# A change to a kernel

A Trainium2 kernel in raw Bass. Each change is traced through the code before it is run; then its result is given, and at the end why.

## The inputs

From the reference program:

~~~python
D_MODEL = 1024
BATCH = 1
SEQ = 256
DEPTH = 2
N_A_LAYERS = DEPTH // 2
N_B_LAYERS = DEPTH - N_A_LAYERS
LRU_WIDTH = D_MODEL * 3 // 2
LRU_BLOCKS = 16
LRU_BLOCK_W = LRU_WIDTH // LRU_BLOCKS
CONV_WIDTH = 4
LRU_C = 8.0
N_Q_HEADS = 16
N_KV_HEADS = 2
GROUP = N_Q_HEADS // N_KV_HEADS
HEAD_DIM = 64
ATT_WIDTH = N_Q_HEADS * HEAD_DIM
WINDOW = 128
BLOCK = 128
EPS = 1e-6
DEPTH_2 = 1
N_HEADS_MOBA = 8
N_HEADS_SB = 8
D_MOBA = N_HEADS_MOBA * HEAD_DIM
D_SB = N_HEADS_SB * HEAD_DIM
MOBA_BLOCK = 256
MOBA_TOP_K = 3
Q_CHUNK = 128
ROPE_THETA = 500000.0
ROPE_DIM = HEAD_DIM // 4
D_FF = 2816
FFN_RES = 0.5
D_IN = 3 * D_MOBA + 3 * D_SB + 2 * D_MODEL
NEG = -1e30
_drawn_inputs = setup_inputs
def setup_inputs(seed=0):
    out = dict(first_inputs(seed))
    for name, value in second_inputs(seed + 1).items():
        if name != "x":
            out[name + "_2"] = value
    return out
def setup_inputs(seed=0):
    import zlib
    import numpy as np
    out = dict(_drawn_inputs(seed))
    spreads = {}
    factors = {'a_norm_g': 5.197,
     'a_gate_r_b': 8.0,
     'a_gate_i_b': 8.0,
     'kv_norm_g': 8.0,
     'k_norm_g': 8.0,
     'b_norm_g': 8.0,
     'q_norm_g': 8.0,
     'sinks': 41.343,
     'ffn1_norm_2': 21.744,
     'mix_norm_2': 21.824,
     'b_gate_2': 200.0,
     'ffn2_norm_2': 23.864}
    for name, (base, spread) in spreads.items():
        noise = np.random.default_rng([zlib.crc32(name.encode()), seed]).standard_normal(out[name].shape)
        drawn = base * np.exp(spread * noise) if base else spread * noise
        out[name] = __import__('jax').numpy.asarray(drawn.astype(out[name].dtype))
    for name, factor in factors.items():
        out[name] = (out[name] * factor).astype(out[name].dtype)
    return out
~~~

## The kernel

This version passes the check below. Parts that the changes do not touch are left out, as marked.

~~~python
from contextlib import ExitStack
import numpy as np
import concourse.bass as bass
from concourse import mybir
F32 = mybir.dt.float32
F32R = mybir.dt.float32r
I32 = mybir.dt.int32
ACT = mybir.ActivationFunctionType
ALU = mybir.AluOpType
P = 128
T = 256
TB = T // P
D = 1024
KD = D // P
LRU = 1536
LT = LRU // P
LB = 96
LG = 4
CONV = 4
LRU_C = 8.0
HD = 64
# ... lines 22 to 24 left out
FT = DFF // P
# ... lines 26 to 38 left out
RING = 4
# ... lines 40 to 45 left out
STOP = 9
# ... lines 47 to 50 left out
CONV_W, CONV_B, BR, BI, LAM = 0, 48, 60, 72, 84
ROWS_A = 96
KV_G, B_G, F1_G, MIX_G, F2_G, FIN_G, B_GATE, K_G, Q_G, FREQ = 0, 8, 16, 24, 32, 40, 48, 64, 65, 66
# ... lines 54 to 59 stand in the diff
    j = np.arange(P)[None, :]
    c[:, IDENT:IDENT + P] = p == j
    same = p // HD == j // HD
    c[:, PERM:PERM + P] = same * (1.0 * ((p % HD == j % HD - 8) & (j % HD < 16) & (j % HD >= 8))
                                  - 1.0 * ((p % HD == j % HD + 8) & (j % HD < 8)))
    c[:, TRI:TRI + P] = p >= j
    c[:, E0:E0 + P] = p == j % HD
    c[:, E1:E1 + P] = p == HD + j % HD
# ... lines 68 to 82 left out
def build(nc, I, out):
    ctx = ExitStack()
    with ctx:
        def sb(name, shape, dt=F32):
            return ctx.enter_context(nc.sbuf_tensor(name, shape, dt))
        def sem(name):
            return ctx.enter_context(nc.semaphore(name))
# ... lines 90 to 96 left out
        arena = sb("arena", [P, 62, T])
        rows_n = sb("rows_n", [KD, P])
        rows_a = sb("rows_a", [ROWS_A, P])
# ... lines 100 to 103 left out
        con = sb("con", [P, N_CONST])
        ones = sb("ones", [P, P])
# ... lines 106 to 117 left out
        std = sb("std", [P, 8])
        rstd = sb("rstd", [P, 8])
# ... lines 120 to 124 left out
        bank = [ctx.enter_context(nc.psum_tensor(f"bank{b}", [P, 512], F32)) for b in range(8)]
        def tiles(t, n=1):
            return arena[:, t:t + n, :].rearrange("p t n -> p (t n)")
        flat = arena[:, :, :].rearrange("p t n -> p (t n)")
        SQ, XNF = 24, 32
        XB, GATE, RR, II, AA = 0, 12, 24, 36, 48
        gate_hi = tiles(AA, 14).rearrange("p (g w n) -> p g w n", g=2, w=2)
        x_in, con_in = sem("x_in"), sem("con_in")
        rows_n_in, rows_a_in, rows_b_in = sem("rows_n_in"), sem("rows_a_in"), sem("rows_b_in")
        pos_in, sink_in, id_in = sem("pos_in"), sem("sink_in"), sem("id_in")
        stage_in = [sem("stage_in0"), sem("stage_in1")]
        gate_in = [sem("gate_in0"), sem("gate_in1")]
        set_done = sem("set_done")
        hi_done, w_done, ring_free = sem("hi_done"), sem("w_done"), sem("ring_free")
        acc_done, x_ready, sq_ready, ms_ready = sem("acc_done"), sem("x_ready"), sem("sq_ready"), sem("ms_ready")
        std_ready, rstd_ready, rb_ready, rb_sb = sem("std_ready"), sem("rstd_ready"), sem("rb_ready"), sem("rb_sb")
        xn_ready, xh_ready, xl_ready = sem("xn_ready"), sem("xh_ready"), sem("xl_ready")
        par_t, par_ready, lam_e, lam_step, lam_ready = (
            sem(n) for n in ("par_t", "par_ready", "lam_e", "lam_step", "lam_ready"))
        conv_b, conv_s, conv_x, xbh, xbl = sem("conv_b"), sem("conv_s"), sem("conv_x"), sem("xbh"), sem("xbl")
        ri_sig = sem("ri_sig")
        lru_a, lru_t, lru_aa, lru_m, lru_s, lru_bx, lru_b, lru_h, lru_silu = (
# ... lines 147 to 152 stand in the diff
        kdup_ps, kdup_ready = sem("kdup_ps"), sem("kdup_ready")
        bias_ready, s_done, s_max, s_neg, p_exp, den_sum, den_inv, p_norm, t_done, t_out, o_done, o_out = (
            sem(n) for n in ("bias_ready", "s_done", "s_max", "s_neg", "p_exp", "den_sum", "den_inv", "p_norm",
                             "t_done", "t_out", "o_done", "o_out"))
        ff_g, ff_u, m_val = sem("ff_g"), sem("ff_u"), sem("m_val")
        silu_b, yb_f, yb_hi, yb_lo = sem("silu_b"), sem("yb_f"), sem("yb_hi"), sem("yb_lo")
        ff_silu, ff_f, ff_hi, ff_lo = sem("ff_silu"), sem("ff_f"), sem("ff_hi"), sem("ff_lo")
        trig_s, trig_r, trig_abs, trig_ready = sem("trig_s"), sem("trig_r"), sem("trig_abs"), sem("trig_ready")
        m_raw, rope_p, rope_a, rope_done = sem("m_raw"), sem("rope_p"), sem("rope_a"), sem("rope_done")
        z_done, z_sb, sb_abs, sb_exp, sb_ln, sp_done, c_done, d_done, w_exp = (
            sem(n) for n in ("z_done", "z_sb", "sb_abs", "sb_exp", "sb_ln", "sp_done", "c_done", "d_done", "w_exp"))
        ym_hi, ym_lo, g_sig = sem("ym_hi"), sem("ym_lo"), sem("g_sig")
        br_done, mg_a, mg_b, mg_f, mg_hi, mg_lo = (
            sem(n) for n in ("br_done", "mg_a", "mg_b", "mg_f", "mg_hi", "mg_lo"))
        fin_t, fin_a, fin_d, out_done = sem("fin_t"), sem("fin_a"), sem("fin_d"), sem("out_done")
# ... lines 168 to 180 left out
            return flat[:, 48 * T + (n % 6) * SC:48 * T + (n % 6 + 1) * SC]
        def stick_sp(n):
# ... lines 183 to 188 stand in the diff
        @block.sync
        def _(sp):
            sp.dma_start(ident, I["constants"][:, IDENT:IDENT + P]).then_inc(id_in, 16)
            sp.dma_start(rows_n[:, :], I["a_norm_g"].rearrange("o (k p) -> (o k) p", p=P)).then_inc(rows_n_in, 16)
            xt = I["x"].rearrange("o (b p) d -> p (o b) d", p=P)
            sp.dma_start(tiles(0, 8).rearrange("p (b d) -> p b d", b=TB), xt).then_inc(x_in, 16)
            def load(chunk, src, first=None):
                if first is not None:
                    sp.wait_ge(w_done, first)
# ... lines 198 to 206 left out
            def stream(chunk, n, view):
# ... lines 208 to 212 left out
                if turns > 1:
                    base = split(chunk + j - 2)
# ... lines 215 to 220 left out
            def pairs(chunk, wa, wb):
                base = split(chunk - 2)
# ... lines 223 to 244 left out
            if STOP < 9:
                sp.wait_ge(x_ready, 4 * (STOP + 1))
# ... lines 247 to 254 left out
        @block.gpsimd
        def _(pool):
# ... lines 257 to 268 stand in the diff
                pool.wait_ge(set_done, 4 + pair)
                for w, name in enumerate(("a_gate_r_w", "a_gate_i_w")):
                    blocks = I[name][0].rearrange("(g b) i j -> b i g j", b=4)
# ... lines 272 to 274 left out
            for first, name, n in ((F1_G, "ffn1_norm_2", KD), (MIX_G, "mix_norm_2", KD), (F2_G, "ffn2_norm_2", KD),
                                   (B_GATE, "b_gate_2", 2 * KD), (B_G, "b_norm_g", KD)):
                pool.dma_start(rows_b[first:first + n, :], I[name].rearrange("o (k p) -> (o k) p", p=P))\
# ... lines 278 to 281 left out
            for h in range(2):
                pool.dma_start(rows_b[K_G:K_G + 1, h * HD:(h + 1) * HD], I["k_norm_g"].rearrange("(o d) -> o d", o=1))\
                    .then_inc(rows_b_in, 16)
                pool.dma_start(rows_b[Q_G:Q_G + 1, h * HD:(h + 1) * HD], I["q_norm_g"]).then_inc(rows_b_in, 16)
            pool.dma_start(rows_b[FREQ:FREQ + 1, :], I["freq"]).then_inc(rows_b_in, 16)
            pool.dma_start(con[:, P:N_CONST], I["constants"][:, P:N_CONST]).then_inc(con_in, 16)
            pool.dma_start(pos[:, :], I["positions_2"].to_broadcast([P, T])).then_inc(pos_in, 16)
            pool.dma_start(sink[:, :], I["sinks"].to_broadcast([P, NQ])).then_inc(sink_in, 16)
# ... lines 290 to 301 left out
            def square_sums(n):
                def plus(a, b, w):
                    pool.tensor_tensor(tiles(SQ + a, w), tiles(SQ + a, w), tiles(SQ + b, w), ALU.add).then_inc(sq_add, 1)
                pool.wait_ge(sq_ready, 4 * n - 2)
                plus(0, 2, 2)
                pool.wait_ge(sq_ready, 4 * n)
                plus(4, 6, 2)
                pool.wait_ge(sq_add, 3 * n - 1)
                plus(0, 4, 2)
                pool.wait_ge(sq_add, 3 * n)
                pool.tensor_tensor(tiles(SQ), tiles(SQ), tiles(SQ + 1), ALU.add).then_inc(sq_sum, 1)
            square_sums(1)
            pool.wait_ge(con_in, 16)
            for h in range(NQ):
# ... lines 316 to 322 stand in the diff
                square_sums(2)
            if STOP >= 4:
# ... lines 325 to 332 stand in the diff
            def passes(dst, slot, c, k, start, stop):
                for n, (w, a) in enumerate(SPLIT):
                    mm = pe.matmul(dst, w[:, slot, c:c + P],
                                   a[:, k, :] if isinstance(k, int) else wide(a[:, bass.ds(k, 1), :]),
                                   start=start and n == 0, stop=stop and n == 2, skip_group_check=True)
                return mm
            def by_token(dst, slot, c, n, k, tb, start, stop):
                for i, (w, a) in enumerate(SPLIT):
                    mm = pe.matmul(dst, a[:, k, tb * P:(tb + 1) * P], w[:, slot, c:c + n],
                                   start=start and i == 0, stop=stop and i == 2, skip_group_check=True)
                return mm
            def col_half(chunk, h, b, first_tile=0, normed=None, ready=None, token=()):
                half = half_of(chunk) + h
                pe.wait_ge(w_done, half + 1 if ready is None else ready)
                for kk in range(4):
                    k = 4 * h + kk
                    if normed is not None:
                        pe.wait_ge(xl_ready, KD * normed + k + 1)
                    if len(token) == 2:
                        for tb in range(TB):
                            mm = by_token(bank[b][:, tb * T:(tb + 1) * T], half % RING, kk * T, T,
                                          first_tile + k, tb, k == 0 and tb == 0, k == KD - 1)
                        continue
                    for m in range(2):
                        if m in token:
                            for tb in range(TB):
                                c = m * T + tb * P
                                mm = by_token(bank[b][:, c:c + P], half % RING, kk * T + m * P, P,
                                              first_tile + k, tb, False, k == KD - 1)
                        else:
                            mm = passes(bank[b][:, m * T:(m + 1) * T], half % RING, kk * T + m * P,
                                        first_tile + k, k == 0 and m == 0, k == KD - 1)
                mm.then_inc(ring_free, 1)
# ... lines 366 to 368 left out
            def row_half(chunk, h, k, acc=(0, 1, 2, 3), first=False, last=None, ready=None):
                half = half_of(chunk) + h
                pe.wait_ge(w_done, half + 1 if ready is None else ready)
                for m in range(KD):
                    mm = passes(bank[acc[m // 2]][:, (m % 2) * T:(m % 2 + 1) * T], half % RING, m * P, k,
                                first and m % 2 == 0, last is not None)
                    if last is not None and m in (1, 3, 5):
                        mm.then_inc(last, 1)
                mm.then_inc(ring_free, 1)
            def mean_squares(n, b):
                pe.wait_ge(sq_sum, n)
                for tb in range(TB):
                    mm = pe.matmul(bank[b][:, tb:tb + 1], tiles(SQ)[:, tb * P:(tb + 1) * P], ones[:, 0:1],
                                   start=True, stop=True)
                mm.then_inc(ms_ready, 1)
            def roots(n, b):
                pe.wait_ge(rstd_ready, n + 1)
                for tb in range(TB):
                    mm = pe.matmul(bank[b][:, tb * P:(tb + 1) * P], n_rstd[:, tb:tb + 1].to_broadcast([P, P]),
# ... lines 388 to 393 stand in the diff
                for tb in range(TB):
                    c = (m % 2) * T + tb * P
# ... lines 396 to 403 stand in the diff
                for w in range(2):
# ... lines 405 to 413 left out
                    for k, m, c in GATE_TILES:
                        q = 3 * w + m
                        done[m] += 1
                        mm = passes(bank[banks[q // 2]][:, (q % 2) * T:(q % 2 + 1) * T], half % RING, c, 8 + 3 * g + k,
                                    done[m] == 1 and q % 2 == 0, done[m] == (2, 3, 2)[m])
                    mm.then_inc(ring_free, 1)
            for c in range(6):
# ... lines 421 to 425 left out
                if c == 0:
                    pe.wait_ge(rows_a_in, 16 * 5)
                    pe.transpose(bank[3][:, 0:ROWS_A], rows_a[:, :], con[0:ROWS_A, IDENT:IDENT + ROWS_A])\
                        .then_inc(par_t, 1)
# ... lines 430 to 433 left out
            pe.wait_ge(conv_x, LT)
            for c in range(6):
# ... lines 436 to 440 left out
                if c == 2:
                    pe.wait_ge(ri_sig, 2 * LG)
                    pe.wait_ge(rows_b_in, 16 * 12)
                    pe.transpose(bank[6][:, 0:ROWS_B], rows_b[:, :], con[0:ROWS_B, IDENT:IDENT + ROWS_B])\
                        .then_inc(par_t, 1)
# ... lines 446 to 452 left out
            def head_squares(n):
                pe.wait_ge(hn_sq, n + 1)
                for c in range(TB if n == 0 else 2 * TB):
                    sq = tiles(49 + 2 * (n % 2), 2)[:, c * P:(c + 1) * P]
                    mm = pe.matmul(bank[7][:, 2 * c:2 * c + 2], sq, con[:, BLK2:BLK2 + 2], start=True, stop=True)
                mm.then_inc(hn_ms, 1)
            def head_roots(n):
                pe.wait_ge(hn_rstd, n + 1)
# ... lines 461 to 469 stand in the diff
                if h == 0 and s >= 2:
                    pe.wait_ge(q_raw, s - 1)
                    if s == 2:
                        pe.wait_ge(v_raw, 2)
                if s == 0:
                    col_half(C_KV, h, 4, first_tile=8, normed=1, token=(1,))
# ... lines 476 to 492 stand in the diff
                                       start=True, stop=True)
                    mm.then_inc(kdup_ps, 1)
            pe.wait_ge(kdup_ready, 1)
            def scores(n, q, k, hrow, t):
                if n < NQ:
                    pe.wait_ge(hn_done, 2 + n // 4)
                if n >= 2:
                    pe.wait_ge(s_max, 2 * (n - 1))
                r = slice(hrow * HD, (hrow + 1) * HD)
# ... lines 502 to 505 left out
            def turn(n):
# ... lines 507 to 510 left out
                for c in range(3):
                    mm = pe.transpose(bank[2 + n % 2][:, c * P:(c + 1) * P], p[:, c * P:(c + 1) * P], ident)
                mm.then_inc(t_done, 1)
# ... lines 514 to 519 left out
            def gated_out(c, h):
                if c == 0 and h == 0:
                    pe.wait_ge(s_max, 2 * NQ)
                    pe.wait_ge(q_raw, 9)
# ... lines 524 to 528 left out
            for r in range(NQ + 5):
# ... lines 530 to 533 left out
                if r >= 5:
                    n = r - 5
                    pe.wait_ge(t_out, n + 1)
                    if n == 0:
                        pe.wait_ge(hn_done, 5)
                    if n % 4 == 0 and n >= 8:
# ... lines 540 to 547 stand in the diff
                for h in range(2):
                    gated_out(c, h)
            if STOP < 3:
                return
            def ffn(n, c_pair, c_down, normed):
                first = n * (FT // 2)
                def pair(j, i=0, normed=None):
                    if j >= 2:
                        pe.wait_ge(ff_u, first + j - 1 + i * 2)
                    for u in range(2):
                        for h in range(2):
# ... lines 559 to 567 stand in the diff
                pair(2)
                with pe.Fori(0, (FT // 2 - 3) // 2) as i:
                    pair(3, i)
                    pair(4, i)
                for c in range(2):
                    pe.wait_ge(ff_lo, first + c + 1)
                    for h in range(2):
                        row_half(c_down + c, h, 8 + 2 * c + h, first=c == 0 and h == 0)
                base = half_of(c_down)
                with pe.Fori(0, 4) as i:
                    for c in range(2):
                        pe.wait_ge(ff_lo, i * 2 + (first + c + 3))
                        for h in range(2):
                            row_half(c_down + c, h, i * 4 + (12 + 2 * c + h), ready=i * 4 + (base + 5 + 2 * c + h))
                pe.wait_ge(ff_lo, first + 11)
# ... lines 583 to 588 left out
            def mix_half(j):
# ... lines 590 to 595 left out
                    else:
                        pe.wait_ge(m_raw, p - before + 1)
# ... lines 598 to 609 stand in the diff
                    pe.matmul(bank[6][:, :], con[:, PERM:PERM + P], tiles(48 + 2 * (n % 2), 2), start=True, stop=True)\
                        .then_inc(rope_p, 1)
# ... lines 612 to 675 left out
            ffn(1, C_F2, C_D2, normed=5)
            if STOP < 6:
                return
            for k in range(KD):
                pe.wait_ge(xn_ready, KD + k + 1)
                for tb in range(TB):
                    c = (k % 4) * P
                    mm = pe.transpose(bank[4 + (k // 4) * 2 + tb][:, c:c + P], tiles(XNF + k)[:, tb * P:(tb + 1) * P],
# ... lines 684 to 690 stand in the diff
                return nc.scalar.activation(out_, in_, func, **kw)
            def hi(n, i=0, step=0):
                if n >= half_of(LIMITS[STOP]):
                    return
                src, landed, count = source(n)
                act.wait_ge(landed, count + i * (16 * step // 4))
                if n >= RING:
                    act.wait_ge(ring_free, n - RING + 1 + i * step)
                f(w_hi[:, n % RING, 0:src.shape[-1]], src, ACT.Copy).then_inc(hi_done, 1)
            def squares(n):
                for b in range(4):
                    act.wait_ge(x_ready, 4 * n + b + 1)
                    f(tiles(SQ + 2 * b, 2), wide(xres[:, 2 * b:2 * b + 2, :]), ACT.Square).then_inc(sq_ready, 1)
            def root(n):
                act.wait_ge(ms_ready, TB + n)
                f(n_std[:, :], bank[2][:, 0:TB], ACT.Sqrt, scale=1.0 / D, bias=eps[:, 0:1])\
# ... lines 707 to 709 left out
            def norm(n, half, sets):
                act.preload_act_table(ACT.Sqrt)
                for h in range(3):
                    hi(half + h)
                for b in range(4):
# ... lines 715 to 726 stand in the diff
                f(tiles(SQ + 4 * tb, 4), tiles(4 * tb, 4), ACT.Square, accum_out=n_ms[:, tb:tb + 1]).then_inc(ms_ready, 1)
            act.wait_ge(ms_ready, 2)
# ... lines 729 to 739 stand in the diff
            act.wait_ge(lam_e, 1)
            f(lam[:, 1, :], lam[:, 0, :], ACT.Exp, scale=-1.0).then_inc(lam_e, 1)
# ... lines 742 to 746 left out
            for n in range(half_of(C_G)):
                hi(n + 4)
# ... lines 749 to 751 left out
                if n in x_end:
                    c = x_end[n]
                    for m in range(2):
                        t = 2 * c + m
                        f(tiles(XB + t), bank[4 + c % 2][:, m * T:(m + 1) * T], ACT.Identity,
                          scale=par_a[:, CONV_W + 3 * LT + t:CONV_W + 3 * LT + t + 1],
                          bias=par_a[:, CONV_B + t:CONV_B + t + 1]).then_inc(conv_b, 1)
# ... lines 759 to 792 left out
            def silu(c):
                if c < 3:
                    act.wait_ge(gate_raw, c + 1)
                    f(tiles(GATE + 2 * c, 2), tiles(GATE + 2 * c, 2), ACT.Silu).then_inc(lru_silu, 1)
                else:
                    act.wait_ge(ring_free, 22 + 2 * c)
                    f(tiles(GATE + 2 * c, 2), bank[4 + c % 2][:, :], ACT.Silu).then_inc(lru_silu, 1)
# ... lines 800 to 821 left out
            def head_square(s):
                act.wait_ge(q_raw, s + 1)
# ... lines 824 to 826 left out
                f(tiles(49 + 2 * (s % 2), w), tiles(t, w), ACT.Square).then_inc(hn_sq, 1)
            def head_root(n):
# ... lines 829 to 845 stand in the diff
            def softmax_exp(n, sinks=None):
                act.wait_ge(s_neg, n + 1)
# ... lines 848 to 851 left out
                if sinks is not None:
# ... lines 853 to 863 left out
            for r in range(NQ + 3):
                if r < NQ:
# ... lines 866 to 881 stand in the diff
            hi(68)
            hi(69)
            if STOP < 3:
                return
            norm(2, half_of(C_F1), [(3, 0)])
            def ffn(n, c_pair, c_down):
# ... lines 888 to 900 stand in the diff
                      tiles(44 + 2 * (j % 2), 2), ACT.Copy).then_inc(ff_hi, 1)
# ... lines 902 to 922 left out
            def mix_values(c):
                act.wait_ge(ring_free, half_of(C_MIX) + 2 * c + 2)
                for tb in range(TB):
                    at = (16 if c < 6 else 20) * T + tb * 512 + (c % 2) * T
                    v = f(flat[:, at:at + T], bank[4 + c % 2][:, tb * T:(tb + 1) * T], ACT.Identity,
                          scale=n_rstd[:, tb:tb + 1])
# ... lines 929 to 931 left out
                f(wide(a_hi[:, 8 + 2 * b:10 + 2 * b, :]), bank[6 + b % 2][:, :], ACT.Copy).then_inc(ym_hi, 1)
# ... lines 933 to 939 stand in the diff
            for j in range(12):
# ... lines 941 to 953 left out
            for r in range(NH + 5):
                if r < NH:
# ... lines 956 to 962 left out
                    f(stick_ln(r), stick_ln(r), ACT.Ln, bias=ones[:, 0:1]).then_inc(sb_ln, 1)
# ... lines 964 to 1002 left out
        def _(dve):
            def lo(n, i=0, step=0):
                if n >= half_of(LIMITS[STOP]):
                    return
                src, _, _ = source(n)
                w = src.shape[-1]
                dve.wait_ge(hi_done, n + 1 + i * step)
                dve.tensor_tensor(w_lo[:, n % RING, 0:w], src, w_hi[:, n % RING, 0:w].bitcast(F32), ALU.subtract)\
                    .then_inc(w_done, 1)
# ... lines 1012 to 1018 left out
            def add(n, b, scale=1.0):
                if n and b == 3:
                    dve.wait_ge(ring_free, half_of(NEXT[n]))
                else:
                    dve.wait_ge(acc_done, (3 * n + 1 if n else 0) + b + 1)
                x, acc = wide(xres[:, 2 * b:2 * b + 2, :]), bank[(0, 1, 4, 5)[b] if n == 2 else b]
                if n == 0:
                    dve.tensor_copy(x, acc[:, :]).then_inc(x_ready, 1)
                else:
                    dve.scalar_tensor_tensor(x, acc[:, :], scale, x, ALU.mult, ALU.add).then_inc(x_ready, 1)
            def residual(n, scale=1.0):
                for b in range(4):
                    add(n, b, scale)
            def root_inv(n):
                dve.wait_ge(std_ready, n + 1)
                dve.reciprocal(n_rstd[:, :], n_std[:, :]).then_inc(rstd_ready, 1)
            def gained_lo(s, dst, k):
                dve.wait_ge(xh_ready, KD * s + k + 1)
# ... lines 1037 to 1055 left out
            def rooted(t, b, scale=1.0):
                y = tiles(t, 2).rearrange("p (t n) -> p t n", t=2)
                x = bank[b][:, :].rearrange("p (t n) -> p t n", t=2)
                by = spread[:, :].unsqueeze(1).to_broadcast([P, 2, T])
                if scale == 1.0:
# ... lines 1061 to 1069 stand in the diff
            dve.wait_ge(rb_ready, 1)
            for k in range(KD + 1):
                if k < KD:
                    dve.scalar_tensor_tensor(tiles(XNF + k), xres[:, k, :], GAINS[0][:, k:k + 1], bank[6][:, 0:T],
                                             ALU.mult, ALU.mult).then_inc(xn_ready, 1)
# ... lines 1075 to 1080 stand in the diff
            dve.tensor_copy(par_a[:, :], bank[3][:, 0:ROWS_A]).then_inc(par_ready, 1)
            steps = [0]
# ... lines 1083 to 1088 left out
            lam_op(dve.tensor_scalar(den, e, 2.0, 1.0, ALU.add, ALU.mult))
# ... lines 1090 to 1103 left out
            for n in range(half_of(C_G)):
# ... lines 1105 to 1107 left out
                if n in x_end:
                    c = x_end[n]
                    dve.wait_ge(conv_b, 2 * c + 2)
                    for tap in range(1, CONV):
                        for m in range(2):
# ... lines 1113 to 1117 left out
                            dve.scalar_tensor_tensor(x[:, tap:T], bank[4 + c % 2][:, m * T:(m + 1) * T - tap],
                                                     par_a[:, w:w + 1], x[:, tap:T], ALU.mult, ALU.add)\
                                .then_inc(conv_x if tap == CONV - 1 else conv_s, 1)
# ... lines 1121 to 1163 left out
            dve.wait_ge(par_t, 3)
# ... lines 1165 to 1177 left out
            for n in range(36, 40):
                lo(n)
            for n in range(40, 44):
                lo(n)
            if STOP < 2:
                residual(1)
                return
            norm(1, 1.0, half_of(C_KV), [(1, 8), (2, 0)])
# ... lines 1186 to 1192 stand in the diff
                if n == 0:
                    t, w, g = 40, 1, par_b[:, K_G:K_G + 1]
                else:
                    t, w, g = 2 * n - 2, 2, q_gain[:, 0:1]
                dve.scalar_tensor_tensor(tiles(t, w), tiles(t, w), g, bank[6][:, 0:w * T], ALU.mult, ALU.mult)\
                    .then_inc(hn_done, 1)
            def swa_out(s):
                dve.wait_ge(ring_free, 46 + 2 * s)
                if s == 0:
                    y = dve.tensor_tensor(tiles(40), bank[4][:, 0:T], spread[:, :], ALU.mult)
                    for tb in range(TB):
                        dve.tensor_scalar(tiles(44)[:, tb * P:(tb + 1) * P], bank[4][:, T + tb * P:T + (tb + 1) * P],
                                          n_rstd[:, tb:tb + 1], 1.0, ALU.mult, ALU.mult).then_inc(v_raw, 1)
                else:
# ... lines 1207 to 1225 stand in the diff
                    dve.wait_ge(t_done, n - 3)
                s, ps = score_buf(n), bank[n % 2]
                for q, (c, w) in enumerate(((0, P), (P, T))):
                    dve.tensor_tensor_reduce(s[:, c:c + w], ps[:, c:c + w], bias[:, T - w:T], 1.0, floor, ALU.add, ALU.max,
# ... lines 1230 to 1233 left out
            def normalise(n, sinks):
# ... lines 1235 to 1237 left out
                if sinks:
                    dve.tensor_tensor(esink[:, c], esink[:, c], rsum[:, c], ALU.add).then_inc(den_sum, 1)
                    dve.wait_ge(den_sum, n + 1)
                    total = esink
                dve.reciprocal(rden[:, c], total[:, c]).then_inc(den_inv, 1)
# ... lines 1243 to 1249 left out
            def gated(c):
                dve.wait_ge(silu_b, c + 1)
# ... lines 1252 to 1257 left out
            def heads_out(b):
                dve.wait_ge(o_done, 4 * b + 4)
                dve.tensor_copy(tiles(16 + 2 * b, 2), bank[6 + b % 2][:, :]).then_inc(o_out, 1)
            for r in range(NQ + 2):
                if r < NQ:
                    dve.wait_ge(bias_ready, r + 1)
# ... lines 1264 to 1275 stand in the diff
            gated(2)
            gated_lo(1)
            gated_lo(2)
            lo(66)
            lo(67)
            heads_out(3)
            gated(3)
            gated_lo(3)
            lo(68)
# ... lines 1285 to 1289 left out
            def angles():
# ... lines 1291 to 1299 left out
                step(dve.tensor_scalar(t, r, 1.0 / TWO_PI, ROUND, ALU.mult, ALU.add))
                step(dve.tensor_scalar(turns, t, -ROUND, 1.0, ALU.add, ALU.mult))
                for part in TURN_PARTS:
                    step(dve.scalar_tensor_tensor(r, turns, -part, r, ALU.mult, ALU.add))
                dve.tensor_scalar(r, r, -PI_LOW, PI_LOW, ALU.max, ALU.min).then_inc(trig_r, 1)
            def ffn(n, c_pair, c_down):
                first, base = n * (FT // 2), half_of(c_pair) + 4
# ... lines 1307 to 1320 stand in the diff
                    dve.wait_ge(ff_u, first + j + 1 + i * 2)
                    dve.tensor_tensor(hid, gate, up, ALU.mult).then_inc(ff_f, 1)
                    lo(base + 4 * j + 3, i, 8)
                    dve.wait_ge(ff_hi, first + j + 1 + i * 2)
# ... lines 1325 to 1348 left out
            def rope(n):
                dve.wait_ge(rope_p, n + 1)
                x = tiles(48 + 2 * (n % 2), 2).rearrange("p (t n) -> p t n", t=2)
                one, two = (tiles(t, 2).rearrange("p (t n) -> p t n", t=2) for t in (52, 54))
                dve.tensor_tensor(one, x, cosine[:, :].unsqueeze(1).to_broadcast([P, 2, T]), ALU.mult).then_inc(rope_a, 1)
                dve.tensor_tensor(two, bank[6][:, :].rearrange("p (t n) -> p t n", t=2),
                                  sine[:, :].unsqueeze(1).to_broadcast([P, 2, T]), ALU.mult).then_inc(rope_a, 1)
                dve.wait_ge(rope_a, 2 * n + 2)
                dve.tensor_tensor(tiles(2 * n, 2), tiles(52, 2), tiles(54, 2), ALU.add).then_inc(rope_done, 1)
# ... lines 1358 to 1364 left out
                rooted(t, 4 + c % 2, SCALE if c in (0, 1, 6, 7) else 1.0).then_inc(m_raw, 1)
# ... lines 1366 to 1374 stand in the diff
                    mix_out(c)
# ... lines 1376 to 1383 stand in the diff
                if 2 <= r < NH + 2:
                    normalise(NQ + r - 2, False)
# ... lines 1386 to 1472 left out
def kernel(**inputs):
# ... lines 1474 to 1477 left out
    con, freq = constants()
# ... lines 1479 to 1487 left out
~~~

## The check

Each version is built for the chip and then run in the instruction-level simulator with its race detector on. The run must end, and the outputs must be finite and agree with the reference within bounds. A version can fail by a data race, a semaphore race, a deadlock, NaN or inf, wrong values, a read of memory that it has not written, or a refusal by the build. The simulator fills memory that was never written with NaN and refuses most reads of bytes that still belong to an earlier tile.

## Change 1, to the kernel above

~~~diff
--- before.py
+++ after.py
@@ -54,6 +54,8 @@
 ROWS_B = 67
 IDENT, PERM, TRI, E0, E1, DIST, CMASK, SBMASK, BLK2 = 0, 128, 256, 384, 512, 640, 896, 1152, 1536
 N_CONST = 1538
+SWA_FILL = {0: 11, 1: 12, 2: 13, 6: 14, 9: 15, 12: 16, 16: 17}
+SWA_SLOT = {2: 12, 6: 13, 9: 14, 12: 15, 16: 16, 17: 17}
 def constants():
     c = np.zeros((P, N_CONST), np.float32)
     p = np.arange(P)[:, None]
@@ -147,6 +149,7 @@
             sem(n) for n in ("lru_a", "lru_t", "lru_aa", "lru_m", "lru_s", "lru_bx", "lru_b", "lru_h", "lru_silu"))
         gate_raw, y_f, y_hi, y_lo = sem("gate_raw"), sem("y_f"), sem("y_hi"), sem("y_lo")
         qg_ready = sem("qg_ready")
+        hn_inv = sem("hn_inv")
         v_raw, sq_add, sq_sum = sem("v_raw"), sem("sq_add"), sem("sq_sum")
         q_raw, hn_sq, hn_ms, hn_std, hn_rstd, hn_rb, hn_done = (
             sem(n) for n in ("q_raw", "hn_sq", "hn_ms", "hn_std", "hn_rstd", "hn_rb", "hn_done"))
@@ -183,6 +186,7 @@
             return flat[:, 24 * T + (n % 2) * SC:24 * T + (n % 2 + 1) * SC]
         def stick_ln(n):
             return flat[:, 27 * T + (n % 3) * SC:27 * T + (n % 3 + 1) * SC]
+        heads_rstd = tiles(45, 2)
         ident = con[:, IDENT:IDENT + P]
         GAINS = [par_n[:, :]] + [par_b[:, g:g + KD] for g in (KV_G, B_G, F1_G, MIX_G, F2_G, FIN_G)]
         block = ctx.enter_context(nc.Block())
@@ -257,12 +261,6 @@
             pool.memset(ones[:, :], 1.0).then_inc(set_done, 1)
             pool.memset(eps[:, :], EPS).then_inc(set_done, 1)
             pool.memset(half_pi[:, :], float(np.pi / 2)).then_inc(set_done, 1)
-            for first, name, n in ((CONV_B, "a_conv_b", LT), (BR, "a_gate_r_b", LT), (BI, "a_gate_i_b", LT),
-                                   (LAM, "a_lambda", LT)):
-                pool.dma_start(rows_a[first:first + n, :], I[name].rearrange("o (k p) -> (o k) p", p=P))\
-                    .then_inc(rows_a_in, 16)
-            pool.dma_start(rows_a[CONV_W:CONV_W + CONV * LT, :],
-                           I["a_conv_w"].rearrange("o c (k p) -> (o c k) p", p=P)).then_inc(rows_a_in, 16)
             pool.memset(gate_st[:, :, :, :], 0.0).then_inc(set_done, 1)
             pool.memset(tiles(AA, 14), 0.0).then_inc(set_done, 1)
             for pair, place in enumerate((gate_st, gate_hi)):
@@ -316,7 +314,7 @@
                 if h >= 3:
                     pool.wait_ge(s_max, 2 * (h - 2))
                 else:
-                    pool.wait_ge(hn_done, 5)
+                    pool.wait_ge(hn_done, 1)
                 pool.tensor_scalar(tiles(53 + h % 3), con[:, DIST:DIST + T], -SLOPES[h], 1.0, ALU.mult, ALU.mult)\
                     .then_inc(bias_ready, 1)
             if STOP >= 3:
@@ -325,8 +323,6 @@
                 square_sums(3)
             if STOP >= 5:
                 square_sums(4)
-            if STOP >= 6:
-                square_sums(5)
         @block.tensor
         def _(pe):
             SPLIT = ((w_hi, a_hi), (w_hi, a_lo), (w_lo, a_hi))
@@ -388,6 +384,8 @@
                                    ident, start=True, stop=True)
                 mm.then_inc(rb_ready, 1)
             pe.wait_ge(id_in, 16)
+            pe.wait_ge(rows_n_in, 16)
+            pe.transpose(bank[5][:, 0:KD], rows_n[:, :], con[0:KD, IDENT:IDENT + KD]).then_inc(par_t, 1)
             pe.wait_ge(x_in, 16)
             xtok = tiles(0, 8).rearrange("p (b d) -> p b d", b=TB)
             for m in range(KD):
@@ -396,8 +394,6 @@
                     mm = pe.transpose(bank[m // 2][:, c:c + P], xtok[:, tb, m * P:(m + 1) * P], ident)
                 if m % 2:
                     mm.then_inc(acc_done, 1)
-            pe.wait_ge(rows_n_in, 16)
-            pe.transpose(bank[5][:, 0:KD], rows_n[:, :], con[0:KD, IDENT:IDENT + KD]).then_inc(par_t, 1)
             roots(0, 6)
             def gates(g):
                 banks = ((0, 1, 2), (3, 6, 7))[g % 2]
@@ -461,9 +457,8 @@
                 if n:
                     pe.wait_ge(hn_done, n)
                 for c in range(TB if n == 0 else 2 * TB):
-                    for h in range(2):
-                        root = rstd[:, 2 * c + h:2 * c + h + 1].to_broadcast([P, HD])
-                        mm = pe.matmul(bank[6][h * HD:(h + 1) * HD, c * P:(c + 1) * P], root, ident, start=True, stop=True)
+                    mm = pe.matmul(bank[6][:, c * P:(c + 1) * P], heads_rstd[:, c * P:(c + 1) * P], ident,
+                                   start=True, stop=True)
                 mm.then_inc(hn_rb, 1)
             def swa_half(j):
                 s, h = divmod(j, 2)
@@ -476,17 +471,21 @@
                 else:
                     col_half(C_KV + s, h, 4 + s % 2, normed=2 if s == 1 else None)
             pe.wait_ge(con_in, 16)
-            for j in range(13):
+            for j in range(11):
                 swa_half(j)
-                if j == 1:
+                if j == 2:
                     mean_squares(1, 2)
-                if j == 2:
+                if j == 3:
                     roots(1, 3)
-                if j % 2 and 3 <= j <= 11:
+                if j == 4:
+                    head_squares(0)
+                if j == 5:
+                    head_roots(0)
+                if j % 2 and 5 <= j:
                     head_squares((j - 3) // 2)
-                if j % 2 == 0 and j >= 4:
+                if j % 2 == 0 and j >= 6:
                     head_roots((j - 4) // 2)
-                if j == 6:
+                if j == 7:
                     pe.wait_ge(hn_done, 1)
                     for i in range(2):
                         mm = pe.matmul(bank[2][:, i * T:(i + 1) * T], con[:, E0 + i * P:E0 + (i + 1) * P], tiles(40),
@@ -540,8 +539,12 @@
                         pe.wait_ge(o_out, n // 4 - 1)
                     kv = n // 8 * HD
                     values(n, 6 + (n // 4) % 2, [vt[:, tb * P + kv:tb * P + kv + HD] for tb in range(TB)], prob_t(n))
-                if r % 2 == 0 and r < 10:
-                    swa_half(13 + r // 2)
+                if r in SWA_FILL:
+                    swa_half(SWA_FILL[r])
+                if r == 0:
+                    head_squares(4)
+                if r == 1:
+                    head_roots(4)
                 if r >= 17:
                     gated_out((r - 17) // 2, (r - 17) % 2)
             for c in range(2, 4):
@@ -559,9 +562,9 @@
                             half = half_of(c_pair) + 4 * j + 2 * u + h
                             col_half(c_pair + u, h, 6 - 2 * (j % 2) + u, normed=normed if u == 0 else None,
                                      ready=half + 1 + i * 8)
-                            if normed is not None and (u, h) == (0, 1):
+                            if normed is not None and (u, h) == (1, 0):
                                 mean_squares(normed - 1, 2)
-                            if normed is not None and (u, h) == (1, 0):
+                            if normed is not None and (u, h) == (1, 1):
                                 roots(normed - 1, 3)
                 pair(0, normed=normed)
                 pair(1)
@@ -598,12 +601,12 @@
                 col_half(C_MIX + c, h, 4 + c % 2, normed=4 if c == 0 else None, token=(0, 1) if c in VALUES else ())
             for j in range(12):
                 mix_half(j)
-                if j == 1:
+                if j == 2:
                     mean_squares(3, 2)
-                if j == 2:
+                if j == 3:
                     roots(3, 3)
-                if j in (4, 6, 8, 10):
-                    n = j // 2 - 2
+                if j in (5, 7, 8, 10):
+                    n = (5, 7, 8, 10).index(j)
                     pe.wait_ge(m_raw, n + 1)
                     if n >= 1:
                         pe.wait_ge(rope_done, n)
@@ -684,7 +687,12 @@
                                       ident)
                     if k % 4 == 3:
                         mm.then_inc(fin_t, 1)
-            mean_squares(5, 2)
+            for k in range(KD):
+                pe.wait_ge(sq_ready, 16 + k // 2 + 1)
+                for tb in range(TB):
+                    mm = pe.matmul(bank[2][:, tb:tb + 1], tiles(SQ + k)[:, tb * P:(tb + 1) * P], ones[:, 0:1],
+                                   start=k == 0 and tb == 0, stop=k == KD - 1, skip_group_check=True)
+            mm.then_inc(ms_ready, 1)
         @block.scalar
         def _(act):
             def f(out_, in_, func, **kw):
@@ -715,12 +723,19 @@
                     act.wait_ge(x_ready, 4 * n + b + 1)
                     for k in (2 * b, 2 * b + 1):
                         gained_hi(*sets[0], k)
-                squares(n)
                 for s, dst in sets[1:]:
                     for k in range(KD):
                         gained_hi(s, dst, k)
+                squares(n)
                 hi(half + 3)
             act.preload_act_table(ACT.Sqrt)
+            act.wait_ge(rows_n_in, 16)
+            for first, name, n in ((CONV_B, "a_conv_b", LT), (BR, "a_gate_r_b", LT), (BI, "a_gate_i_b", LT),
+                                   (LAM, "a_lambda", LT)):
+                act.dma_start(rows_a[first:first + n, :], I[name].rearrange("o (k p) -> (o k) p", p=P))\
+                    .then_inc(rows_a_in, 16)
+            act.dma_start(rows_a[CONV_W:CONV_W + CONV * LT, :],
+                          I["a_conv_w"].rearrange("o c (k p) -> (o c k) p", p=P)).then_inc(rows_a_in, 16)
             act.wait_ge(set_done, 3)
             act.wait_ge(x_in, 16)
             for tb in range(TB):
@@ -729,11 +744,11 @@
             f(n_std[:, :], n_ms[:, :], ACT.Sqrt, scale=1.0 / D, bias=eps[:, 0:1]).then_inc(std_ready, 1)
             hi(0)
             hi(1)
-            hi(2)
-            hi(3)
             for k in range(KD):
                 act.wait_ge(xn_ready, k + 1)
                 f(a_hi[:, k, :], tiles(XNF + k), ACT.Copy).then_inc(xh_ready, 1)
+            hi(2)
+            hi(3)
             act.wait_ge(par_ready, 2)
             lam_p = par_a[:, LAM:LAM + LT]
             f(lam[:, 0, :], lam_p, ACT.Abs).then_inc(lam_e, 1)
@@ -829,17 +844,21 @@
                 w = 2 * TB * (1 if n == 0 else 2)
                 act.wait_ge(hn_ms, n + 1)
                 f(std[:, 0:w], bank[7][:, 0:w], ACT.Sqrt, scale=1.0 / HD, bias=eps[:, 0:1]).then_inc(hn_std, 1)
-            for j in range(13):
-                hi(48 + j)
-                if j == 1:
+            for j in range(12):
+                if j == 2:
+                    hi(48 + j)
                     root(1)
-                if j == 2:
+                    continue
+                if j == 4:
+                    head_root(0)
+                if j % 2 and 5 <= j:
+                    head_root((j - 3) // 2)
+                if j == 3:
                     head_square(0)
-                if j % 2 and 3 <= j <= 11:
-                    head_root((j - 3) // 2)
                 if j % 2 and 3 <= j <= 9:
                     head_square(j // 2)
-                if j == 6:
+                hi(48 + j)
+                if j == 7:
                     act.wait_ge(kdup_ps, 1)
                     f(tiles(41, 2), bank[2][:, :], ACT.Copy).then_inc(kdup_ready, 1)
             act.preload_act_table(ACT.Exp)
@@ -866,16 +885,18 @@
                     softmax_exp(r, sink[:, r:r + 1])
                 if r >= 3:
                     turned(r - 3)
-                if r % 2 and r < 10:
-                    hi(61 + r // 2)
+                if r in SWA_SLOT:
+                    hi(48 + SWA_SLOT[r])
                 if r == NQ:
-                    act.wait_ge(q_raw, 9)
-                    for c in range(4):
+                    act.wait_ge(q_raw, 8)
+                    for c in range(3):
                         f(tiles(8 + 2 * c, 2), tiles(8 + 2 * c, 2), ACT.Silu).then_inc(silu_b, 1)
                 if r == NQ + 1:
                     out_hi(0)
                     out_hi(1)
             out_hi(2)
+            act.wait_ge(q_raw, 9)
+            f(tiles(14, 2), tiles(14, 2), ACT.Silu).then_inc(silu_b, 1)
             hi(66)
             hi(67)
             out_hi(3)
@@ -888,13 +909,15 @@
                 first, base = n * (FT // 2), half_of(c_pair) + 4
                 def pair(j, i=0):
                     hi(base + 4 * j, i, 8)
+                    hi(base + 4 * j + 1, i, 8)
                     if j == 0:
+                        hi(base + 2)
                         root(2 * n + 2)
-                    hi(base + 4 * j + 1, i, 8)
                     act.wait_ge(ff_g, first + j + 1 + i * 2)
                     gate = tiles(40 + 2 * (j % 2), 2)
                     f(gate, gate, ACT.Silu).then_inc(ff_silu, 1)
-                    hi(base + 4 * j + 2, i, 8)
+                    if j:
+                        hi(base + 4 * j + 2, i, 8)
                     hi(base + 4 * j + 3, i, 8)
                     act.wait_ge(ff_f, first + j + 1 + i * 2)
                     f(wide(a_hi[:, bass.ds(i * 4 + (8 + 2 * j), 2), :]) if j >= 3 else wide(a_hi[:, 8 + 2 * j:10 + 2 * j, :]),
@@ -933,7 +956,7 @@
             H_M = half_of(C_MIX)
             def mix_slot(j):
                 hi(H_M + 4 + j)
-                if j == 1:
+                if j == 2:
                     root(3)
                 if j in (9, 11, 21, 23):
                     mix_values(j // 2)
@@ -1061,9 +1084,11 @@
                     return dve.tensor_tensor(y, x, by, ALU.mult)
                 return dve.scalar_tensor_tensor(y, x, scale, by, ALU.mult, ALU.mult)
             root_inv(0)
-            residual(0)
+            add(0, 0)
+            add(0, 1)
+            add(0, 2)
             lo(0)
-            lo(1)
+            add(0, 3)
             dve.wait_ge(par_t, 1)
             dve.tensor_copy(par_n[:, :], bank[5][:, 0:KD]).then_inc(par_ready, 1)
             dve.wait_ge(par_ready, 1)
@@ -1075,6 +1100,8 @@
                 if k >= 1:
                     dve.wait_ge(xh_ready, k)
                     low(k - 1, tiles(XNF + k - 1), 1).then_inc(xl_ready, 1)
+                if k == 4:
+                    lo(1)
             lo(2)
             lo(3)
             dve.wait_ge(par_t, 2)
@@ -1186,7 +1213,10 @@
             def head_inv(n):
                 w = 2 * TB * (1 if n == 0 else 2)
                 dve.wait_ge(hn_std, n + 1)
-                dve.reciprocal(rstd[:, 0:w], std[:, 0:w]).then_inc(hn_rstd, 1)
+                dve.reciprocal(rstd[:, 0:w], std[:, 0:w]).then_inc(hn_inv, 1)
+                dve.wait_ge(hn_inv, n + 1)
+                dve.tensor_copy(heads_rstd[:, 0:w * HD].rearrange("p (h n) -> p h n", n=HD),
+                                rstd[:, 0:w].unsqueeze(2).to_broadcast([P, w, HD])).then_inc(hn_rstd, 1)
             def head_scaled(n):
                 dve.wait_ge(hn_rb, n + 1)
                 dve.wait_ge(q_raw, n + 1)
@@ -1207,19 +1237,28 @@
                     y = rooted(2 * s - 2, 4 + s % 2)
                 y.then_inc(q_raw, 1)
             dve.wait_ge(qg_ready, 1)
-            for j in range(13):
-                lo(48 + j)
-                if j == 1:
+            def swa_slot(j):
+                if j == 2:
+                    lo(48 + j)
                     root_inv(1)
-                if j == 2:
+                    return
+                if j == 3:
                     roots_out(1)
                     dve.wait_ge(rstd_ready, 2)
                     swa_out(0)
                 if j % 2 and j >= 3:
                     swa_out(j // 2)
+                if j == 4:
+                    head_inv(0)
+                if j % 2 and 5 <= j <= 11:
+                    if j == 5:
+                        head_scaled(0)
                     head_inv((j - 3) // 2)
-                if j % 2 == 0 and j >= 4:
+                if j % 2 == 0 and 6 <= j <= 12:
                     head_scaled((j - 4) // 2)
+                lo(48 + j)
+            for j in range(12):
+                swa_slot(j)
             def masked_max(n, bias, floor):
                 dve.wait_ge(s_done, n + 1)
                 if n >= 4:
@@ -1264,12 +1303,11 @@
                     masked_max(r, tiles(53 + r % 3), sink[:, r:r + 1])
                 if r >= 2:
                     normalise(r - 2, True)
-                if r % 2 and r < 10:
-                    lo(61 + r // 2)
-                    if r // 2 % 2 == 0:
-                        swa_out(6 + r // 4)
-                if r in (9, 13, 17):
-                    heads_out((r - 9) // 4)
+                if r in SWA_SLOT:
+                    swa_slot(SWA_SLOT[r])
+                if r in (11, 14):
+                    heads_out((r - 11) // 3)
+            heads_out(2)
             gated(0)
             gated(1)
             gated_lo(0)
@@ -1307,14 +1345,15 @@
                 def pair(j, i=0):
                     gate, up, hid = (tiles(t + 2 * (j % 2), 2) for t in (40, 36, 44))
                     lo(base + 4 * j, i, 8)
-                    if j == 0:
-                        root_inv(2 * n + 2)
                     lo(base + 4 * j + 1, i, 8)
                     if j == 0:
+                        lo(base + 2)
+                        root_inv(2 * n + 2)
                         roots_out(2 * n + 2)
                     dve.wait_ge(ring_free, base + 4 * j - 2 + i * 8)
                     rooted(40 + 2 * (j % 2), 6 - 2 * (j % 2)).then_inc(ff_g, 1)
-                    lo(base + 4 * j + 2, i, 8)
+                    if j:
+                        lo(base + 4 * j + 2, i, 8)
                     dve.wait_ge(ring_free, base + 4 * j + i * 8)
                     rooted(36 + 2 * (j % 2), 7 - 2 * (j % 2)).then_inc(ff_u, 1)
                     dve.wait_ge(ff_silu, first + j + 1 + i * 2)
@@ -1366,9 +1405,9 @@
             def mix_slot(j):
                 lo(H_M + 4 + j)
                 c = j // 2
-                if j == 1:
+                if j == 2:
                     root_inv(3)
-                if j == 2:
+                if j == 3:
                     roots_out(3)
                     mix_out(0)
                 if j % 2 and j >= 3 and c not in (4, 5, 10, 11):
@@ -1376,8 +1415,8 @@
             dve.wait_ge(trig_ready, 1)
             for j in range(12):
                 mix_slot(j)
-                if j in (4, 6, 8, 10):
-                    rope(j // 2 - 2)
+                if j in (5, 7, 8, 10):
+                    rope((5, 7, 8, 10).index(j))
             for r in range(NH + 5):
                 if r < NH:
                     masked_max(NQ + r, con[:, CMASK:CMASK + T], -3e38)
~~~

### Trace

Step 1. Hunks in order.
- `SWA_FILL`, `SWA_SLOT`: new tables of r to j.
- Semaphore `hn_inv`; `heads_rstd = tiles(45, 2)`, arena tiles 45 and 46.
- Five `rows_a` DMAs leave the pool queue for the ACT queue (`rows_a_in`).
- Pool bias tiles 53 to 55 wait `hn_done` 1, not 5; `square_sums(5)` goes.
- PE: `rows_n` transpose (bank 5) comes before the x transposes.
- PE `head_roots`: one matmul per c from `heads_rstd` into bank 6.
- PE swa loop is 11 halves; the rest move to `SWA_FILL`; `mean_squares`, `roots`, head steps and kdup shift.
- PE ffn pair 0 and mix: `mean_squares`/`roots` one half later; rope matmuls at j 5, 7, 8, 10.
- PE final: 16 accumulating matmuls in bank 2.
- ACT and DVE: matching reorders of `hi`, `lo`, `squares`, `add(0, b)`, swa slots, silu, `heads_out`, `root(3)`, `roots_out(3)`, `rope`.

Step 2. Startup. The `rows_n` transpose waits `id_in` and `rows_n_in`; bank 5 is separate from the x banks 0 to 3. Five DMAs of 16 still reach `rows_a_in` 80, which PE awaits with `16 * 5`. Can moving `hi(2)`, `hi(3)` behind the xh loop block DVE? DVE needs `hi_done` 1 for `lo(0)` and 2 for `lo(1)` at k=4; both precede the ACT loop. `add(0, 3)` needs only `acc_done` 4, and the wait on `par_ready` 1 after a later DVE copy covers its write before `xres` is read. No cycle.

Step 3. `heads_rstd`. `head_inv(n)` writes `rstd`, waits `hn_inv` n+1, copies w*HD = 256 or 512 columns, which fits two tiles. Who could still read the previous contents? PE `head_roots(n-1)`. `head_inv(n)` waits `hn_std` n+1, from ACT after `hn_ms` n+1, from `head_squares(n)`, issued after `head_roots(n-1)`: at j=5 roots 0 then squares 1, at j=6 roots 1, at j=7 squares 2, at r=0 squares 4 after j=10 roots 3. The Trainium skill's TensorE page says matmuls complete in program order, so the overwrite is ordered. The matmul with `ident` gives rstd[token, head] at row 64h and up, as before. Other users of tiles 45 and 46 in the omitted `score_buf` and `prob_t` are not shown.

Step 4. Swa loop by hand, half 44+j assumed from `hi(48 + j)` and RING 4. j=2: `lo(50)`, then `root_inv(1)` needs `std_ready` from ACT `root(1)`, which needs `mean_squares(1, 2)` after half 2. j=3: `roots_out(1)` needs `roots(1, 3)` after half 3, whose weights came in `norm`. `swa_out(0)` waits `ring_free` 46, `swa_out(1)` 48: both met. PE half 4 needs `q_raw` 1 and `v_raw` 2: met there. j=5: DVE `swa_out(2)` (50), `head_scaled(0)`, `head_inv(1)`; ACT `head_root(1)` then `head_square(2)` on `q_raw` 3. j=11: `head_root(4)` needs `head_squares(4)`, issued by PE at r=0 after half 11, needing `lo(55)` from j=7. It proceeds.

Step 5. Attention loop. Half 12 at r=1 needs `lo(56)`; half 13 at r=2 needs `lo(57)`. `head_scaled(4)` at DVE r=2 needs `head_roots(4)` at PE r=1; PE r=5 then sees `hn_done` 5. Half 16 at r=12 needs `q_raw` 7 from slot 13 at r=6. Half 17 at r=16 needs `lo(61)`, also r=6. Slot 17 at r=17 needs `ring_free` 62, half 17. `heads_out(0)` at r=11 needs `o_done` 4 (PE r=8), `heads_out(1)` at r=14 needs 8 (PE r=12); PE r=13 and r=17 need `o_out` 1 and 2. ACT at r=16 wants `q_raw` 8, from slot 15 at r=12. At r=17 ACT issues `hi(65)` before `out_hi(0)`, so DVE's `lo(65)` is fed. No cycle in the printed waits.

Step 6. Bias tiles. The pool now writes 53 to 55 after `hn_done` 1. Head squares use 49 to 52 and `heads_rstd` 45 to 46, so no printed access overlaps.

Step 7. FFN pair 0. ACT fills base, base+1, base+2, each needing one of PE's first three halves, then `root` needs `mean_squares` after (1, 0). DVE runs `lo` of the same three, then `root_inv`, then `roots_out` on `roots` after (1, 1), whose weights came from `norm`. Consistent.

Step 8. Final sums. `start` only at k=0, tb=0 clears bank 2's bits; column 1 then overwrites where its bit is clear, and later k accumulate. `ms_ready` still gains one. Can bank 2 still be read by a residual add? PE has by then awaited `xn_ready` KD+8 for every k, and the last x tiles follow all four adds. That closes.

Step 9. Mix ropes. DVE runs `mix_slot(j)`, then `rope` at j 5, 7, 8, 10. At j=3: `roots_out(3)`, `mix_out(0)`, `mix_out(1)`. At j=5, c=2: `mix_out(2)` runs inside `mix_slot(5)`, and only afterwards `rope(0)`. Where does `mix_out(2)` write? Its t lies in omitted lines, but both rope sides read `tiles(48 + 2 * (n % 2), 2)`: ropes 0 and 2 both use 48 and 49. Chunks 4 and 5 are excluded, so chunks 0 to 3 give exactly the four `m_raw` counts awaited as `n + 1`; the third raw chunk, c=2, must therefore be in 48 and 49 for rope 2.

Before, `rope(0)` came at j=4 and its `dve.wait_ge(rope_p, n + 1)` preceded `mix_out(2)`. Now that wait comes after the overwrite.

Step 10. Is PE's read of tile 48 ordered before it by anything else? PE issues half 5 with its `ring_free` increment, then waits `m_raw` 1, then issues the PERM matmul reading tiles 48 and 49. DVE's `mix_out(2)` needs half 5 only, whose increment comes before that matmul. `rope_p` 1 follows the matmul, but DVE awaits it only later, in `rope(0)`. So the DVE write and PE read are unordered, and DVE's `one` product would use chunk 2 in place of chunk 0. At j=7 the same happens with `mix_out(3)` and `rope(1)` on tiles 50 and 51. If the omitted head of `mix_out` waited on `rope_done`, DVE would instead wait on itself; the old order needed no such wait.

Step 11. Weighing. Steps 2 to 8 leave no printed fault. Step 9 is met on every schedule: a tile still needed by rope 0 is rewritten without order against PE's matmul. The race detector should report it before the wrong values are compared; a hang is the lesser alternative. The forecast is a data race.

Verdict before the run: it fails with a data race (chance of passing: 5 in 100).

### Result

The version failed with a data race.

~~~text
RaceCondition: Single-core race (core 0)
WRITE(arena) without proper synchronization with prior op READ(arena) which is PE instruction #3592, but this WRITE is only synchronized with PE instructions through #3591.
Prior Instruction I-3693 :  PE Matmult wait:S[m_raw]>=1 out=[dt.float32@bank6_set:[[512, 128], [1, 512]]] in=[dt.float32@arena_set+12288:[[15872, 128], [1, 512]], dt.float32@con_set+128:[[1538, 128], [1, 128]]] start_tensor_calc=True stop_tensor_calc=True tile_size=(128, 128) tile_position=(0, 0)  update:S[rope_p]++1
Current Instruction I-8413 : DVE TensorTensor wait:S[ring_free]>=142 out=[dt.float32@arena_set+12288:[[15872, 128], [1, 512]]] in=[dt.float32@bank4_set:[[512, 128], [1, 512]], dt.float32@spread_set:[[256, 128], [0, 2], [1, 256]]] op=AluOpType.mult  update:S[m_raw]++1
~~~

## Trying a fix

Steps 9 and 10 found it. PE I-3693 (`m_raw` >= 1, updates `rope_p`) reads arena offset 12288, which is 48 * 256, tile 48. DVE I-8413 writes there from `bank4`. The move of ropes 0 and 1 to j 5 and 7 must go, on both engines.

~~~diff
--- before.py
+++ after.py
@@ -606,6 +606,6 @@
                 if j == 3:
                     roots(3, 3)
-                if j in (5, 7, 8, 10):
-                    n = (5, 7, 8, 10).index(j)
+                if j in (4, 6, 8, 10):
+                    n = j // 2 - 2
                     pe.wait_ge(m_raw, n + 1)
                     if n >= 1:
@@ -1416,6 +1416,6 @@
             for j in range(12):
                 mix_slot(j)
-                if j in (5, 7, 8, 10):
-                    rope((5, 7, 8, 10).index(j))
+                if j in (4, 6, 8, 10):
+                    rope(j // 2 - 2)
             for r in range(NH + 5):
                 if r < NH:
~~~

DVE now awaits `rope_p` 1 at j=4 and 2 at j=6, before `mix_out(2)` and `mix_out(3)`. Their inputs exist: `mix_out(0)` and `mix_out(1)` run at j=3, after `roots_out(3)`, so PE's waits on `m_raw` 1 and 2 can end. The later `mean_squares` and `roots` stay. The remaining risk is a hidden fault in `ffn(1)` or the final accumulating sums, which the failing run may not have reached. Chance of passing: 85 in 100.

The patched version passed the check.

The run confirms that ropes 0 and 1 at j 4 and 6 on both engines remove the race, and that `ffn(1)` and the final sums pass in the simulator; the patched version was not run on a chip. The patch cures the fault. It gives up the later places of these two ropes, so chunks 2 and 3 again wait behind them. The two hunks were not tested apart, so the run does not show that the move must go on PE too, as the try says. In the printed lines DVE's hunk alone puts the wait on `rope_p` ahead of `mix_out(2)` and `mix_out(3)`, and no printed wait closes a cycle with PE's matmuls left at j 5 and 7. PE's hunk alone would order the matmul's read before the overwrite through `ring_free`, but DVE's product in `rope(0)` would still read chunk 2.

## Why change 1 failed

The rule comes from the code and the message: a reused tile may be rewritten only after every read of its old contents. Where the reader is another engine, a wait must order that read before the write. Here the write waited only for `ring_free`, up to PE instruction #3591, and the read is #3592. Before the change, DVE's wait in `rope(n)` stood ahead of the next write to the same pair of tiles. A chip would be harmed too: the Trainium skill's overview page says engines synchronise only through semaphores, and in DVE's program order `rope(0)` multiplies the cosine by chunk 2's data.

The trace in hindsight. The forecast of a data race was right, and steps 9 and 10 decided it.

Step 9 inferred the destination of `mix_out` from rope's operands, because the lines are left out; the address in the message settles it. The alternative in step 10, a wait on `rope_done` in the omitted head, did not come about: the run ended in a race at that write and not in a hang.

Step 3 left other users of tiles 45 and 46 open, and step 8 rested on adds that are partly left out. The patched version keeps both changes and passes in the simulator. The second overwrite, `mix_out(3)` before `rope(1)` at j=7, was not reported; the patched version does not have it.

To carry over. When a change delays a consumer inside a loop whose producer alternates between two buffers, check that the producer's next write to the same buffer is still ordered after every read of the old contents, by a wait for another engine's reads and, for its own engine's steps, by the place in the program together with a wait or an explicit drain, here DVE's wait on `rope_a` in `rope(n)`. Shifting both engines' consumer steps alike does not by itself keep this order.
